# A change to a kernel

A Trainium2 kernel in Tile for eight cores. Each change is traced through the code before it is run; then its result is given, and at the end why.

## The reference

~~~python
import math
import jax, jax.numpy as jnp
from jax import lax
import numpy as np
D_MODEL = 2048
BATCH = 1
SEQ = 1024
DEPTH = 1
HEAD_DIM = 64
N_Q_HEADS = D_MODEL // 128
N_KV_HEADS = 4
Q_PER_KV = N_Q_HEADS // N_KV_HEADS
ATTN_W = N_Q_HEADS * HEAD_DIM
KV_W = N_KV_HEADS * HEAD_DIM
WINDOW = 128
BLOCK = 128
SSM_W = D_MODEL // 2
GROUP = 16
N_GROUPS = SSM_W // GROUP
STATE = 64
IN_SIZES = (ATTN_W, KV_W, KV_W, ATTN_W, SSM_W, SSM_W, D_MODEL, D_MODEL)
IN_W = sum(IN_SIZES)
NORM_EPS = 1e-6
kernel_name = "hybrid_swa_sink_s5_gated_merge"
def rms_norm(x, w):
    xf = x.astype(jnp.float32)
    y = xf * lax.rsqrt(jnp.mean(xf * xf, axis=-1, keepdims=True) + NORM_EPS)
    return (y * w.astype(jnp.float32)).astype(x.dtype)
def sliding_window_attention(q, k, v, sinks):
    b, l = q.shape[0], q.shape[1]
    nb = l // BLOCK
    qb = q.reshape(b, nb, BLOCK, N_KV_HEADS, Q_PER_KV, HEAD_DIM)
    kb = k.reshape(b, nb, BLOCK, N_KV_HEADS, HEAD_DIM)
    vb = v.reshape(b, nb, BLOCK, N_KV_HEADS, HEAD_DIM)
    k_prev = jnp.concatenate([jnp.zeros_like(kb[:, :1]), kb[:, :-1]], axis=1)
    v_prev = jnp.concatenate([jnp.zeros_like(vb[:, :1]), vb[:, :-1]], axis=1)
    kk = jnp.concatenate([k_prev, kb], axis=2)
    vv = jnp.concatenate([v_prev, vb], axis=2)
    scale = 1.0 / math.sqrt(HEAD_DIM)
    scores = jnp.einsum('bnqgrd,bnsgd->bngrqs', qb, kk).astype(jnp.float32) * scale
    q_loc = jnp.arange(BLOCK)[:, None] + BLOCK
    k_loc = jnp.arange(2 * BLOCK)[None, :]
    diff = q_loc - k_loc
    k_abs = (jnp.arange(nb)[:, None, None] - 1) * BLOCK + k_loc[None]
    valid = (diff >= 0)[None] & (diff < WINDOW)[None] & (k_abs >= 0)
    scores = jnp.where(valid[None, :, None, None], scores, -1e30)
    sink = jnp.broadcast_to(
        sinks.astype(jnp.float32).reshape(1, 1, N_KV_HEADS, Q_PER_KV, 1, 1),
        scores.shape[:-1] + (1,))
    probs = jax.nn.softmax(jnp.concatenate([scores, sink], axis=-1), axis=-1)[..., :-1]
    out = jnp.einsum('bngrqs,bnsgd->bnqgrd', probs.astype(v.dtype), vv)
    return out.reshape(b, l, ATTN_W)
def s5_ssm(u, A_re, A_im, log_dt, B_re, B_im, C_re, C_im, D_skip):
    dt = jnp.exp(log_dt)[:, None]
    mag = jnp.exp(dt * A_re)
    ab_re = mag * jnp.cos(dt * A_im)
    ab_im = mag * jnp.sin(dt * A_im)
    num_re = ab_re - 1.0
    num_im = ab_im
    den = A_re * A_re + A_im * A_im
    cf_re = (num_re * A_re + num_im * A_im) / den
    cf_im = (num_im * A_re - num_re * A_im) / den
    bu_re = jnp.einsum('blgh,gph->blgp', u, B_re)
    bu_im = jnp.einsum('blgh,gph->blgp', u, B_im)
    b_re = cf_re * bu_re - cf_im * bu_im
    b_im = cf_re * bu_im + cf_im * bu_re
    a_re = jnp.broadcast_to(ab_re, b_re.shape)
    a_im = jnp.broadcast_to(ab_im, b_im.shape)
    def combine(e1, e2):
        a1r, a1i, b1r, b1i = e1
        a2r, a2i, b2r, b2i = e2
        return (a2r * a1r - a2i * a1i,
                a2r * a1i + a2i * a1r,
                a2r * b1r - a2i * b1i + b2r,
                a2r * b1i + a2i * b1r + b2i)
    _, _, s_re, s_im = lax.associative_scan(combine, (a_re, a_im, b_re, b_im), axis=1)
    y = (jnp.einsum('blgp,ghp->blgh', s_re, C_re)
         - jnp.einsum('blgp,ghp->blgh', s_im, C_im)
         + D_skip * u)
    return y
def setup_float32(seed: int = 0) -> dict:
    key = jax.random.key(0)
    ks = jax.random.split(key, 20)
    f32 = jnp.float32
    n = jnp.arange(STATE, dtype=f32)
    x = jax.random.normal(ks[0], (BATCH, SEQ, D_MODEL), f32)
    norm_w = 1.0 + 0.02 * jax.random.normal(ks[1], (D_MODEL,), f32)
    w_in = jax.random.normal(ks[2], (D_MODEL, IN_W), f32) * D_MODEL ** -0.5
    q_norm_w = 1.0 + 0.02 * jax.random.normal(ks[3], (HEAD_DIM,), f32)
    k_norm_w = 1.0 + 0.02 * jax.random.normal(ks[4], (HEAD_DIM,), f32)
    sinks = jax.random.normal(ks[5], (N_Q_HEADS,), f32)
    w_attn_proj = jax.random.normal(ks[6], (ATTN_W, D_MODEL), f32) * ATTN_W ** -0.5
    A_re = -0.5 + 0.01 * jax.random.normal(ks[7], (N_GROUPS, STATE), f32)
    A_im = math.pi * n[None, :] + 0.01 * jax.random.normal(ks[8], (N_GROUPS, STATE), f32)
    log_dt = jax.random.uniform(ks[9], (N_GROUPS,), f32, math.log(1e-3), math.log(1e-1))
    b_scale = (2.0 * GROUP) ** -0.5
    B_re = jax.random.normal(ks[10], (N_GROUPS, STATE, GROUP), f32) * b_scale
    B_im = jax.random.normal(ks[11], (N_GROUPS, STATE, GROUP), f32) * b_scale
    c_scale = (2.0 * STATE) ** -0.5
    C_re = jax.random.normal(ks[12], (N_GROUPS, GROUP, STATE), f32) * c_scale
    C_im = jax.random.normal(ks[13], (N_GROUPS, GROUP, STATE), f32) * c_scale
    D_skip = jax.random.normal(ks[14], (N_GROUPS, GROUP), f32)
    w_glu = jax.random.normal(ks[15], (SSM_W, 2 * SSM_W), f32) * SSM_W ** -0.5
    b_glu = 0.01 * jax.random.normal(ks[16], (2 * SSM_W,), f32)
    w_ssm_proj = jax.random.normal(ks[17], (SSM_W, D_MODEL), f32) * SSM_W ** -0.5
    w_out = jax.random.normal(ks[18], (D_MODEL, D_MODEL), f32) * D_MODEL ** -0.5
    return {"x": x, "norm_w": norm_w, "w_in": w_in, "q_norm_w": q_norm_w,
            "k_norm_w": k_norm_w, "sinks": sinks, "w_attn_proj": w_attn_proj,
            "A_re": A_re, "A_im": A_im, "log_dt": log_dt, "B_re": B_re, "B_im": B_im,
            "C_re": C_re, "C_im": C_im, "D_skip": D_skip, "w_glu": w_glu,
            "b_glu": b_glu, "w_ssm_proj": w_ssm_proj, "w_out": w_out}
def reference_float32(x, norm_w, w_in, q_norm_w, k_norm_w, sinks, w_attn_proj, A_re, A_im,
              log_dt, B_re, B_im, C_re, C_im, D_skip, w_glu, b_glu, w_ssm_proj, w_out):
    b, l, _ = x.shape
    split_pts = list(np.cumsum(IN_SIZES)[:-1])
    f32 = jnp.float32
    for _layer in range(DEPTH):
        h = rms_norm(x, norm_w)
        proj = h @ w_in
        q, k, v, a_gate, u, z, g_a, g_s = jnp.split(proj, split_pts, axis=-1)
        q = rms_norm(q.reshape(b, l, N_Q_HEADS, HEAD_DIM), q_norm_w)
        k = rms_norm(k.reshape(b, l, N_KV_HEADS, HEAD_DIM), k_norm_w)
        v = v.reshape(b, l, N_KV_HEADS, HEAD_DIM)
        attn = sliding_window_attention(q, k, v, sinks)
        y_a = (attn * jax.nn.silu(a_gate)) @ w_attn_proj
        u_g = u.reshape(b, l, N_GROUPS, GROUP).astype(f32)
        y_ssm = s5_ssm(u_g, A_re.astype(f32), A_im.astype(f32), log_dt.astype(f32),
                       B_re.astype(f32), B_im.astype(f32), C_re.astype(f32),
                       C_im.astype(f32), D_skip.astype(f32))
        y_ssm = jax.nn.gelu(y_ssm.reshape(b, l, SSM_W)).astype(x.dtype)
        glu_a, glu_b = jnp.split(y_ssm @ w_glu + b_glu, 2, axis=-1)
        y_s = (glu_a * jax.nn.sigmoid(glu_b) * jax.nn.silu(z)) @ w_ssm_proj
        merged = jax.nn.sigmoid(g_a) * y_a + jax.nn.sigmoid(g_s) * y_s
        x = x + merged @ w_out
    return x
_drawn_inputs = setup_float32
def setup_float32(seed=0):
    import zlib
    import numpy as np
    out = dict(_drawn_inputs(seed))
    spreads = {}
    factors = {'norm_w': 8.0,
     'q_norm_w': 8.0,
     'k_norm_w': 8.0,
     'sinks': 120.986,
     'A_re': 64.0,
     'A_im': 64.0,
     'log_dt': 64.0,
     'B_re': 64.0,
     'B_im': 64.0,
     'C_re': 64.0,
     'C_im': 64.0,
     'b_glu': 56.206}
    for name, (base, spread) in spreads.items():
        noise = np.random.default_rng([zlib.crc32(name.encode()), seed]).standard_normal(out[name].shape)
        drawn = base * np.exp(spread * noise) if base else spread * noise
        out[name] = __import__('jax').numpy.asarray(drawn.astype(out[name].dtype))
    for name, factor in factors.items():
        out[name] = (out[name] * factor).astype(out[name].dtype)
    return out
def setup_inputs():
    return {k: jnp.asarray(v).astype(jnp.bfloat16) for k, v in setup_float32(0).items()}
def reference(**inputs):
    out = reference_float32(**{k: v.astype(jnp.float32) for k, v in inputs.items()})
    return jax.tree.map(lambda v: v.astype(jnp.bfloat16), out)
~~~

## The kernel

This version passes the check below. Parts that the changes do not touch are left out, as marked.

~~~python
import math
from concourse import mybir
import concourse.bass as bass
from concourse.replica_groups import PhysicalAddress, get_dma_mask_from_physical, logical_to_physical_core_id
BF = mybir.dt.bfloat16
F32 = mybir.dt.float32
AF = mybir.ActivationFunctionType
ALU = mybir.AluOpType
AX = mybir.AxisListType
MAGIC = 12582912.0
TURN = 6.283185
PIECES = [(0, 2), (2, 2), (4, 4), (8, 4), (12, 4)]
GROUPS = [list(range(8))]
SEGS = [(0, 256), (256, 256), (512, 256), (768, 128), (896, 128)]
def input_shard_spec():
    r = ("core_a", "core_b", "hbm")
    return {
        "A_re": (r, None), "A_im": (r, None), "log_dt": (r,),
        "B_re": (r, None, None), "B_im": (r, None, None),
        "C_re": (r, None, None), "C_im": (r, None, None),
        "D_skip": (r, None), "sinks": (r,),
        "w_attn_proj": (None, r), "w_ssm_proj": (None, r),
    }
def kernel(tc, ins, outs):
    nc = tc.nc
    V, A, G, T = nc.vector, nc.scalar, nc.gpsimd, nc.tensor
# ... lines 27 to 33 left out
    def chip(arm):
        first = arm.logical - arm.logical % 8
        return arm.logical % 8, [logical_to_physical_core_id(first + r, arm.node_id_4, trn_type="TRN2") for r in range(8)]
    def engines(a, b):
        return bin(get_dma_mask_from_physical(a, b)).count("1")
    def after(dma, inst):
        tc.add_manual_dep(dma.ins, inst.ins.name, mybir.DependencyInfo(
            mybir.DependencyClass.Sync, mybir.DependencyReason.DATA), reason="load order")
    from contextlib import ExitStack
    with ExitStack() as st:
        st.enter_context(nc.allow_non_contiguous_dma(reason="small parameter loads"))
        st.enter_context(nc.allow_low_precision(reason="bf16 operands"))
        cst = st.enter_context(tc.sbuf_pool(name="cst", bufs=1))
# ... lines 47 to 49 left out
        def R(kb, shape, dt, name):
            return reg.tile(shape, dt, name=name, offset=int(kb * 1024))
        ps = st.enter_context(tc.psum_pool(name="ps", bufs=1))
        def bank(tag, shape=(128, 512), dt=F32):
            return ps.tile(list(shape), dt, name=tag, tag=tag, bufs={"mm": 2, "aux": 3, "att": 3}[tag])
        ET = mybir.EngineType
# ... lines 56 to 62 left out
        def load_w(name, off, kb, n=128):
            t = R(kb, [128, 16, n], BF, name)
            d = nc.sync.dma_start(out=t[:], in_=w_in[:, :, bass.ds(pid * n + off, n)])
            return t, d
        wu, _ = load_w("wu", 2560, 32)
        a8 = cst.tile([8, 2, 64], BF, name="a8")
        A.dma_start(out=a8[:, 0], in_=ins["A_re"][:, :])
        A.dma_start(out=a8[:, 1], in_=ins["A_im"][:, :])
        ldt = cst.tile([128, 8], BF, name="ldt")
        A.dma_start(out=ldt[:], in_=ins["log_dt"][:].unsqueeze(0).to_broadcast([128, 8]))
        nw16 = cst.tile([16, 128], BF, name="nw16")
        A.dma_start(out=nw16[:], in_=ins["norm_w"].rearrange("(k p) -> k p", p=128))
        cl = cst.tile([128, 2, 2, 64], BF, name="cl")
        for i, nm in enumerate(("C_re", "C_im")):
            nc.sync.dma_start(out=cl[:, i, 0], in_=ins[nm].rearrange("g h p -> (g h) p"))
        dsk8 = cst.tile([8, 16], BF, name="dsk8")
        nc.sync.dma_start(out=dsk8[:], in_=ins["D_skip"][:, :])
        kqw = cst.tile([128, 2, 64], BF, name="kqw")
        snk = cst.tile([128, 2], BF, name="snk")
# ... lines 82 to 84 left out
        idf = cst.tile([128, 128], F32, name="idf")
        G.memset(idf[:], 1.0)
        G.affine_select(out=idf[:], in_=idf[:], pattern=[[-1, 128]], compare_op=ALU.is_equal, fill=0.0, base=0, channel_multiplier=1)
        idb = cst.tile([128, 128], BF, name="idb")
        hp = tc.manual_schedule(engines={ET.DVE, ET.PE, ET.Pool, ET.Activation})
        hp.__enter__()
        V.tensor_copy(idb[:], idf[:])
        bri = cst.tile([128, 2, 8, 16], BF, name="bri")
        for i, nm in enumerate(("B_re", "B_im")):
            for hf in range(2):
                G.dma_start(out=bri[64 * hf:64 * hf + 64, i], in_=ins[nm].rearrange("g p h -> p g h"))
        mhalf = cst.tile([128, 8], F32, name="mhalf")
        V.memset(mhalf[:], -0.5)
        NT = 17
        ntab = cst.tile([128, NT], F32, name="ntab")
        G.iota(ntab[:, 0:9], pattern=[[1, 9]], base=0, channel_multiplier=0, allow_small_or_imprecise_dtypes=True)
        G.iota(ntab[:, 9:17], pattern=[[-1, 8]], base=7, channel_multiplier=0, allow_small_or_imprecise_dtypes=True)
        ctab = cst.tile([128, 128], F32, name="ctab")
        G.iota(ctab[:], pattern=[[1, 128]], base=0, channel_multiplier=0, allow_small_or_imprecise_dtypes=True)
        ph = cst.tile([128, 4], F32, name="ph")
        V.memset(ph[0:64, 0:1], 0.25)
        V.memset(ph[64:128, 0:1], 0.0)
        V.memset(ph[0:64, 1:2], 0.5)
        V.memset(ph[64:128, 1:2], 0.25)
        V.memset(ph[0:64, 2:3], 1.0)
        V.memset(ph[64:128, 2:3], -1.0)
        V.memset(ph[:, 3:4], 0.25 * TURN)
        ss = cst.tile([128, 2], F32, name="ss")
        rs = cst.tile([128, 1], F32, name="rs")
        dtb = cst.tile([128, 8], F32, name="dtb")
        r8 = cst.tile([8, 2, 2, 64], BF, name="r8")
        prm = cst.tile([128, 2, 8], F32, name="prm")
        ZT = cst.tile([128, 2, 8], F32, name="ZT")
        dg = cst.tile([128, 128], BF, name="dg")
        nwf = cst.tile([128, 16], F32, name="nwf")
        junk = R(88, [128, 2048], BF, "junk")
        hm = [R(160 + k0 / 4, [128, n, 128], BF, f"hm{k0}") for k0, n in PIECES]
        hT = [R(2 * k0, [128, 8, n, 128], BF, f"hT{k0}") for k0, n in PIECES]
        at = {k0 + i: (j, i) for j, (k0, n) in enumerate(PIECES) for i in range(n)}
        def H(k, r0, r1=None):
            j, i = at[k]
            return hT[j][:, r0, i] if r1 is None else hT[j][:, r0:r1, i]
        kT = R(124, [128, 8, 128], BF, "kT")
        vb = big.tile([128, 8, 64], BF, name="vb")
        xcm = tc.collective(replica_groups=GROUPS, shared_outs=[t[:] for t in hT] + [kT[:], vb[:]], sems=len(PIECES) + 2)
        xcc = xcm.__enter__()
        A.activation(out=dtb[:], in_=ldt[:], func=AF.Exp)
        V.tensor_copy(r8[:], a8[:].unsqueeze(2).to_broadcast([8, 2, 2, 64]))
        pp = bank("aux", [128, 2, 8], BF)
        for j in range(2):
            T.transpose(pp[:, j], r8[:, j].rearrange("p a d -> p (a d)"), idb[0:8, 0:8])
        pn = bank("aux", [128, 16], BF)
        T.transpose(pn[:], nw16[:], idb[0:16, 0:16])
        V.tensor_copy(prm[:], pp[:])
        V.tensor_tensor(out=ZT[:], in0=prm[:], in1=dtb[:].unsqueeze(1).to_broadcast([128, 2, 8]), op=ALU.mult)
        V.tensor_copy(nwf[:], pn[:])
        V.scalar_tensor_tensor(out=junk[:, 0:1024], in0=xs[:, 0:1024], scalar=1.0, in1=xs[:, 0:1024], op0=ALU.mult, op1=ALU.mult, accum_out=ss[:, 0:1])
        A.activation(out=junk[:, 1024:2048], in_=xs[:, 1024:2048], func=AF.Square, accum_out=ss[:, 1:2])
        V.tensor_tensor(out=rs[:], in0=ss[:, 0:1], in1=ss[:, 1:2], op=ALU.add)
        V.tensor_scalar(rs[:], rs[:], 1.0 / 2048, 1e-6, ALU.mult, ALU.add)
        G.tensor_tensor(out=rs[:], in0=rs[:], in1=mhalf[:, 0:1], op=ALU.pow)
        Z, TH = ZT[:, 0], ZT[:, 1]
        def frac(t, tmp):
            V.tensor_scalar(tmp, t, MAGIC, MAGIC, ALU.add, ALU.subtract)
            V.tensor_tensor(out=t, in0=t, in1=tmp, op=ALU.subtract)
        t88 = cst.tile([128, 8], F32, name="t88")
        V.tensor_scalar(TH, TH, 1.0 / (2 * math.pi), None, ALU.mult)
        frac(TH, t88[:])
        thb = TH.unsqueeze(2).to_broadcast([128, 8, NT])
        ntb = ntab[:].unsqueeze(1).to_broadcast([128, 8, NT])
        NA = 16 * NT + 24
# ... lines 156 to 161 left out
        rc = R(86, [128, 8, NT], F32, "rc")
        mag = R(86.75, [128, 8, NT], F32, "mag")
        V.tensor_tensor(out=zn[:], in0=Z.unsqueeze(2).to_broadcast([128, 8, NT]), in1=ntb, op=ALU.mult)
        A.activation(out=tn[:], in_=zn[:], func=AF.Tanh, scale=0.5)
        XYa = ang[:, 0:16 * NT].rearrange("p (x g n) -> p x g n", x=2, g=8)
        V.tensor_tensor(out=nth[:], in0=thb, in1=ntb, op=ALU.mult)
        V.tensor_scalar(dg[:], idf[:], rs[:, 0:1], None, ALU.mult)
        hp4 = []
        for j in range(4):
            p = bank(("att", "aux")[j % 2], [128, 4, 128])
            hp4.append(p)
            for i in range(4):
                k = 4 * j + i
                mx0 = T.matmul(p[:, i], lhsT=xs[:, 128 * k:128 * k + 128], rhs=dg[:], start=True, stop=True)
            if j == 3:
                wqkv = R(36, [128, 16, 192], BF, "wqkv")
                nc.sync.dma_start(out=wqkv[:, 0:8, 0:128], in_=w_in[:, 0:8, bass.ds(pid * 128, 128)])
                after(nc.sync.dma_start(out=wqkv[:, 8:16, 0:128], in_=w_in[:, 8:16, bass.ds(pid * 128, 128)]), mx0)
            for m, (k0, n) in enumerate(PIECES):
                if k0 // 4 != j:
                    continue
                if j % 2 == 0:
                    V.tensor_tensor(out=hm[m][:], in0=p[:, k0 % 4:k0 % 4 + n], in1=nwf[:, k0:k0 + n].unsqueeze(2).to_broadcast([128, n, 128]), op=ALU.mult)
                else:
                    for i in range(n):
                        A.activation(out=hm[m][:, i], in_=p[:, i], func=AF.Copy, scale=nwf[:, k0 + i:k0 + i + 1])
        dsin = cst.tile([128, 1], F32, name="dsin")
        A.activation(out=dsin[:], in_=ph[:, 1:2], func=AF.Sin)
        warm = bank("aux")
        for i in range(6):
            T.matmul(warm[:], lhsT=idb[:], rhs=xs[:, 0:512], start=True, stop=True)
        for i in range(2):
            V.tensor_scalar(XYa[:, i], nth[:], ph[:, i:i + 1], None, ALU.add)
        misc = ang[:, 16 * NT:].rearrange("p (a g) -> p a g", a=3)
        V.tensor_scalar(misc[:, 0], TH, 0.25, None, ALU.add)
        V.tensor_copy(misc[:, 1], TH)
        V.tensor_scalar(misc[:, 2], TH, 0.5, None, ALU.mult)
        frac(ang[:], angt[:])
        mask = cst.tile([128, 256], BF, name="mask")
        incs = [xcc.remote_dma_broadcast_einops(hT[j][:], hm[j][:], remote_sem=xcc.sems[j], repeat="R p k t -> S p R k t") for j in range(len(PIECES))]
        G.memset(mask[:], 0.0)
        G.affine_select(out=mask[:], in_=mask[:], pattern=[[-1, 256]], compare_op=ALU.is_ge, fill=-1e30, base=128, channel_multiplier=1)
        G.affine_select(out=mask[:], in_=mask[:], pattern=[[1, 256]], compare_op=ALU.is_gt, fill=-1e30, base=0, channel_multiplier=-1)
        V.tensor_copy(cl[:, :, 1], cl[:, :, 0])
        pc = bank("aux", [128, 2, 128], BF)
        for i in range(2):
            T.transpose(pc[:, i], cl[:, i].rearrange("p a d -> p (a d)"), idb[:])
        cri = R(94.25, [128, 2, 8, 16], F32, "cri")
        V.tensor_scalar(cri[:].rearrange("p i g h -> p (i g h)"), pc[:].rearrange("p i m -> p (i m)"), ph[:, 2:3], None, ALU.mult)
        d8 = cst.tile([8, 8, 16], BF, name="d8")
        V.tensor_copy(d8[:], dsk8[:].unsqueeze(1).to_broadcast([8, 8, 16]))
        pd = bank("aux", [128, 8], BF)
        T.transpose(pd[:], d8[:].rearrange("p t h -> p (t h)"), idb[0:8, 0:8])
        dsk = cst.tile([128, 8], BF, name="dsk")
        V.tensor_copy(dsk[:], pd[:])
        V.tensor_scalar(rc[:], tn[:], -1.0, 1.0, ALU.mult, ALU.add)
        V.reciprocal(out=rc[:], in_=rc[:])
        psi = cst.tile([128, 8], F32, name="psi")
        V.tensor_scalar(psi[:], TH, 8.0, None, ALU.mult)
        frac(psi[:], t88[:])
        V.tensor_scalar(psi[:], psi[:], ph[:, 2:3], None, ALU.mult)
        V.scalar_tensor_tensor(out=mag[:], in0=tn[:], scalar=1.0, in1=rc[:], op0=ALU.add, op1=ALU.mult)
        A.activation(out=sn[:], in_=ang[:], func=AF.Sin, scale=TURN)
        em1 = cst.tile([128, 8], F32, name="em1")
        V.scalar_tensor_tensor(out=em1[:], in0=tn[:, :, 1], scalar=2.0, in1=rc[:, :, 1], op0=ALU.mult, op1=ALU.mult)
        sm = sn[:, 16 * NT:].rearrange("p (a g) -> p a g", a=3)
        XY = R(92, [128, 2, 8, NT], F32, "XY")
        V.tensor_tensor(out=XY[:], in0=sn[:, 0:16 * NT].rearrange("p (x g n) -> p x g n", x=2, g=8),
                        in1=mag[:].unsqueeze(1).to_broadcast([128, 2, 8, NT]), op=ALU.mult)
        nr = cst.tile([128, 2, 8], F32, name="nr")
        na = cst.tile([128, 2, 8], F32, name="na")
        den = cst.tile([128, 8], F32, name="den")
        cf = cst.tile([128, 2, 8], F32, name="cf")
        V.tensor_tensor(out=nr[:, 0], in0=em1[:], in1=sm[:, 0], op=ALU.mult)
        V.tensor_tensor(out=na[:, 0], in0=sm[:, 2], in1=sm[:, 2], op=ALU.mult)
        V.scalar_tensor_tensor(out=nr[:, 0], in0=na[:, 0], scalar=-2.0, in1=nr[:, 0], op0=ALU.mult, op1=ALU.add)
        V.tensor_tensor(out=nr[:, 1], in0=mag[:, :, 1], in1=sm[:, 1], op=ALU.mult)
        V.tensor_tensor(out=na[:], in0=prm[:], in1=prm[:], op=ALU.mult)
        V.tensor_tensor(out=den[:], in0=na[:, 0], in1=na[:, 1], op=ALU.add)
        V.reciprocal(out=den[:], in_=den[:])
        V.tensor_tensor(out=na[:], in0=nr[:], in1=prm[:], op=ALU.mult)
        V.tensor_tensor(out=cf[:, 0], in0=na[:, 0], in1=na[:, 1], op=ALU.add)
        V.tensor_tensor(out=na[:, 0], in0=nr[:, 1], in1=prm[:, 0], op=ALU.mult)
        V.tensor_tensor(out=na[:, 1], in0=nr[:, 0], in1=prm[:, 1], op=ALU.mult)
        V.tensor_tensor(out=cf[:, 1], in0=na[:, 0], in1=na[:, 1], op=ALU.subtract)
        V.tensor_tensor(out=cf[:], in0=cf[:], in1=den[:].unsqueeze(1).to_broadcast([128, 2, 8]), op=ALU.mult)
        cfb = cf[:].unsqueeze(3).to_broadcast([128, 2, 8, 8])
        XP = R(93.25, [128, 4, 8, 8], F32, "XP")
        Xd, Yd = XY[:, 0, :, 9:17], XY[:, 1, :, 9:17]
        V.tensor_tensor(out=XP[:, 0:2], in0=XY[:, :, :, 9:17], in1=cfb, op=ALU.mult)
        V.tensor_tensor(out=XP[:, 0], in0=XP[:, 0], in1=XP[:, 1], op=ALU.add)
        V.tensor_tensor(out=XP[:, 2], in0=Yd, in1=cf[:, 0].unsqueeze(2).to_broadcast([128, 8, 8]), op=ALU.mult)
        V.tensor_tensor(out=XP[:, 3], in0=Xd, in1=cf[:, 1].unsqueeze(2).to_broadcast([128, 8, 8]), op=ALU.mult)
        V.tensor_tensor(out=XP[:, 2], in0=XP[:, 2], in1=XP[:, 3], op=ALU.subtract)
        WT = R(164, [128, 8, 9, 16], BF, "WT")
        V.memset(WT[:, :, 8], 0.0)
        wt2 = R(112, [128, 2, 8, 128], F32, "wt2")
        for i in range(2):
            V.tensor_tensor(out=wt2[:, i].rearrange("p g (n h) -> p g n h", h=16),
                            in0=XP[:, 2 * i].unsqueeze(3).to_broadcast([128, 8, 8, 16]),
                            in1=bri[:, i].unsqueeze(2).to_broadcast([128, 8, 8, 16]), op=ALU.mult)
        V.tensor_tensor(out=WT[:, :, 0:8].rearrange("p g n h -> p g (n h)"), in0=wt2[:, 0], in1=wt2[:, 1], op=ALU.add)
        rot = R(128, [128, 2, 1024], F32, "rot")
        rtmp = R(136, [128, 1024], F32, "rtmp")
        for g in range(8):
            A.activation(out=rot[:, 1, 128 * g:128 * g + 128], in_=ctab[:], func=AF.Copy, scale=psi[:, g:g + 1])
        frac(rot[:, 1], rtmp[:])
        A.activation(out=rot[:, 0], in_=rot[:, 1], func=AF.Abs)
        A.activation(out=rot[:, 1], in_=rot[:, 1], func=AF.Sin, scale=TURN)
        A.activation(out=rot[:, 0], in_=rot[:, 0], func=AF.Sin, scale=-TURN, bias=ph[:, 3:4])
        kw = cst.tile([128, 64], F32, name="kw")
        snkf = cst.tile([128, 2], F32, name="snkf")
        swp = cst.tile([128, 128], BF, name="swp")
        V.tensor_tensor(out=kw[:], in0=kqw[:, 0], in1=kqw[:, 1], op=ALU.mult)
        V.tensor_copy(snkf[:], snk[:])
        V.tensor_copy(swp[:, 0:64], idb[:, 64:128])
        V.tensor_copy(swp[:, 64:128], idb[:, 0:64])
        V0 = R(155.5, [128, 8, 9, 16], BF, "V0")
        vt2 = R(144, [128, 2, 8, 144], F32, "vt2")
        def v0_part(i):
            if i < 2:
                G.tensor_tensor(out=vt2[:, i].rearrange("p g (n h) -> p g n h", h=16),
                                in0=XY[:, i, :, 0:9].unsqueeze(3).to_broadcast([128, 8, 9, 16]),
                                in1=cri[:, i].unsqueeze(2).to_broadcast([128, 8, 9, 16]), op=ALU.mult)
            else:
                G.tensor_tensor(out=V0[:].rearrange("p g n h -> p g (n h)"), in0=vt2[:, 0], in1=vt2[:, 1], op=ALU.add)
        for j in range(len(PIECES)):
            xcc.wait_inc(xcc.sems[j], incs[j], acquire=[hT[j][:]])
            if j < 3:
                v0_part(j)
        hp.__exit__(None, None, None)
        pu = [bank("mm") for _ in range(2)]
        pqs, hls = {}, {}
        for i in range(3):
            pqs[i] = bank("att", [128, 2, 192])
        def q_piece(k0, n, parts=(0, 1, 2)):
            for i in parts:
                for b in range(2):
                    for k in range(k0, k0 + n):
                        T.matmul(pqs[i][:, b, 0:128], lhsT=H(k, 2 * i + b), rhs=wqkv[:, k, 0:128],
                                 start=(k == 0 and b == 0), stop=(k == 15 and b == 1))
        for j, (k0, n) in enumerate(PIECES):
            for hf in range(2):
                for k in range(k0, k0 + n):
                    mu = T.matmul(pu[hf][:], lhsT=wu[:, k], rhs=H(k, 4 * hf, 4 * hf + 4), start=(k == 0), stop=(k == 15))
            if j == 0:
                gate = mu
            if j < 2:
                q_piece(k0, n)
            elif j == 2:
                q_piece(4, 4, (0, 1))
            elif j == 3:
                q_piece(4, 4, (2,))
                q_piece(8, 4, (0,))
        after(nc.sync.dma_start(out=wqkv[:, :, 128:192], in_=w_in[:, :, bass.ds(quad * 64 + odd * 256 + 1024, 64)]), gate)
        wa, d = load_w("wa", 1536, 48)
        after(d, gate)
        wz, d = load_w("wz", 3584, 44)
        after(d, gate)
        wg = R(68, [128, 8, 2, 128], BF, "wg")
        for i in range(2):
            d = nc.sync.dma_start(out=wg[:, :, i], in_=w_glu[:, :, bass.ds(pid * 128 + 1024 * i, 128)])
            after(d, gate)
        bglu = cst.tile([128, 2], BF, name="bglu")
        for i in range(2):
            nc.sync.dma_start(out=bglu[:, i:i + 1], in_=ins["b_glu"][:].unsqueeze(1)[bass.ds(pid * 128 + 1024 * i, 128), :])
        wga, d = load_w("wga", 4608, 52, 256)
        after(d, gate)
        wgs, d = load_w("wgs", 6656, 60, 256)
        after(d, gate)
        wap = R(72, [128, 8, 256], BF, "wap")
        after(nc.sync.dma_start(out=wap[:], in_=w_ap), gate)
        wsp = R(76, [128, 8, 256], BF, "wsp")
        after(nc.sync.dma_start(out=wsp[:], in_=w_sp), gate)
        m8 = R(144, [128, 8, 128], F32, "m8")
        qT = R(116, [128, 8, 4, 128], BF, "qT")
        kTs = R(126, [128, 8, 128], BF, "kTs")
        ks = R(106, [128, 8, 2, 64], BF, "ks")
        vs = R(110, [128, 8, 64], BF, "vs")
        hls = {}
        def q_last():
            pqs[3] = bank("att", [128, 2, 192])
            for b in range(2):
                for k in range(16):
                    T.matmul(pqs[3][:, b, 0:128], lhsT=H(k, 6 + b), rhs=wqkv[:, k, 0:128], start=(k == 0), stop=(k == 15))
        def kv_part(i):
            for b in range(2):
                for k in range(16):
                    T.matmul(pqs[i][:, b, 128:192], lhsT=H(k, 2 * i + b), rhs=wqkv[:, k, 128:192], start=(k == 0), stop=(k == 15))
        def norm(i):
# ... lines 352 to 355 left out
            rq = wk.tile([128, 2, 3], F32, name="rq", tag="rq")
# ... lines 357 to 372 left out
        def t_q(i):
            p = bank("att", [128, 2, 4, 128], BF)
            for j in range(2):
                for e in range(2):
                    for s in range(2):
                        T.transpose(p[:, j, 2 * e + s], hls[i][:, j, e, s].rearrange("p a d -> p (a d)"), idb[:])
            if i % 2 == 0:
                V.tensor_copy(qT[:, 2 * i:2 * i + 2], p[:])
            else:
                A.activation(out=qT[:, 2 * i:2 * i + 2], in_=p[:], func=AF.Copy)
        def swap_kv():
            p = bank("att", [128, 8, 128], BF)
            for b in range(8):
                T.transpose(p[:, b], ks[:, b].rearrange("p a d -> p (a d)"), idb[:])
            A.activation(out=kTs[:, 0:4], in_=p[:, 0:4], func=AF.Copy)
            V.tensor_copy(kTs[:, 4:8], p[:, 4:8])
            for arm in tc.SwitchCoreId([ET.Pool], n=256):
# ... lines 390 to 392 left out
                for p in (first, first + 1):
                    to = PhysicalAddress.from_phys(phys[p], node_id=arm.node_id_4)
                    xcc.remote_dma(dst[:], src[:], remote_sem=xcc.sems[len(PIECES) + sem], pid=to.pnc, routing_id=to.rid,
                                  dma_engine_mask=get_dma_mask_from_physical(phys[rank], phys[p]))
                for i, t in enumerate((kT, vb)):
                    xcc.wait_inc(xcc.sems[len(PIECES) + i], engines(phys[first + i], phys[rank]), acquire=[t[:]])
            xcm.__exit__(None, None, None)
        sa = big.tile([128, 1024], BF, name="sa")
        zs = big.tile([128, 1024], BF, name="zs")
        mg = {}
        def silu2(s, hf):
            def done(p):
                t = wk.tile([128, 512], BF, name="ta", tag="gt", bufs=4)
                A.activation(out=t[:], in_=p[:], func=AF.Tanh, scale=0.5)
                V.scalar_tensor_tensor(out=s[:, 512 * hf:512 * hf + 512], in0=t[:], scalar=1.0, in1=p[:], op0=ALU.add, op1=ALU.mult)
            return done
        def gate_of(hf, i, m, f):
            def done(p):
                g = R(36 + 4 * hf + 2 * i + m, [128, 512], BF, f"mg{hf}{i}{m}")
                A.activation(out=g[:], in_=p[:], func=AF.Tanh, scale=0.5)
                V.tensor_scalar(g[:], g[:], f, f, ALU.mult, ALU.add)
                mg[hf, i, m] = g
            return done
        units = [(wa, 0, h, silu2(sa, h)) for h in range(2)] + [(wz, 0, h, silu2(zs, h)) for h in range(2)]
        for h in range(2):
            units += [((wga, wgs)[i], 128 * m, h, gate_of(h, i, m, (0.5, 0.125)[i])) for i in range(2) for m in range(2)]
        def filler():
            for w, c0, hf, done in units:
                p = bank("mm")
                for k in range(16):
                    T.matmul(p[:], lhsT=w[:, k, c0:c0 + 128], rhs=H(k, 4 * hf, 4 * hf + 4), start=(k == 0), stop=(k == 15))
                    if k == 15:
                        done(p)
                    yield
        fl = filler()
        done_f = [0]
        def F(n):
            done_f[0] += n
            for _ in range(n):
                next(fl)
        uT = R(160, [128, 1024], BF, "uT")
        ub = R(157.75, [128, 8, 8, 16], BF, "ub")
        U = R(175, [128, 8, 128], BF, "U")
        WS = R(168, [128, 8, 192], BF, "WS")
        def ssm_a0():
            V.tensor_copy(uT[:, 0:512], pu[0][:])
            V.tensor_copy(uT[:, 512:1024], pu[1][:])
        def ssm_ws():
            pw = bank("aux", [128, 8, 128], BF)
            for g in range(8):
                T.transpose(pw[:, g], WT[:, g, 0:8].rearrange("p n h -> p (n h)"), idb[:])
            A.activation(out=WS[:, :, 0:128], in_=pw[:], func=AF.Copy)
            V.tensor_copy(WS[:, :, 128:192], pw[:, :, 0:64])
        def ssm_a():
            ptc = bank("aux", [128, 8, 128], BF)
            uv = uT[:].rearrange("p (c t) -> p t c", t=8)
            for t in range(8):
                T.transpose(ptc[:, t], uv[:, t], idb[:])
            for i in range(2):
                src = ptc[:, 4 * i:4 * i + 4].rearrange("p t (g h) -> p t g h", g=8)
                dst = ub[:, :, 4 * i:4 * i + 4].rearrange("p g t h -> p t g h")
                if i == 0:
                    V.tensor_copy(dst, src)
                else:
                    A.activation(out=dst, in_=src, func=AF.Copy)
        def ssm_b():
            pt = bank("aux", [128, 8, 128], BF)
            for g in range(8):
                T.transpose(pt[:, g], ub[:, g].rearrange("p t h -> p (t h)"), idb[:])
            V.tensor_copy(U[:, 0:4], pt[:, 0:4])
            A.activation(out=U[:, 4:8], in_=pt[:, 4:8], func=AF.Copy)
# ... lines 464 to 472 left out
        TP = R(173, [128, 8, 128], BF, "TP")
        def ssm_c(g4):
            sl = slice(512 * g4, 512 * g4 + 512)
            for sw, (dst, tab) in enumerate(((w1, 0), (w2, 1))):
                p = bank("aux")
                for i in range(4):
                    g = 4 * g4 + i
                    T.matmul(p[:, 128 * i:128 * i + 128], lhsT=WS[:, g, 64 * sw:64 * sw + 128], rhs=U[:, g], start=True, stop=True)
                V.tensor_tensor(out=dst[:, sl], in0=p[:], in1=rot[:, tab, sl], op=ALU.mult)
            V.tensor_tensor(out=w1[:, sl], in0=w1[:, sl], in1=w2[:, sl], op=ALU.add)
            V.tensor_tensor_scan(rr[:, sl], m8[:].rearrange("p g c -> p (g c)")[:, sl], w1[:, sl], 0.0, ALU.mult, ALU.add)
            A.activation(out=rrb[:, sl], in_=rr[:, sl], func=AF.Copy)
        def ssm_d(g4):
            sl = slice(512 * g4, 512 * g4 + 512)
            gs4 = slice(4 * g4, 4 * g4 + 4)
            p = bank("aux")
            G.tensor_tensor(out=d1[:, sl], in0=rr[:, sl], in1=rot[:, 0, sl], op=ALU.mult)
            T.matmul(p[:], lhsT=swp[:], rhs=rrb[:, sl], start=True, stop=True)
            V.tensor_tensor(out=d2[:, sl], in0=p[:], in1=rot[:, 1, sl], op=ALU.mult)
            V.tensor_tensor(out=sp[:, gs4, 1:128], in0=d1[:].rearrange("p (g c) -> p g c", g=8)[:, gs4, 0:127],
                            in1=d2[:].rearrange("p (g c) -> p g c", g=8)[:, gs4, 0:127], op=ALU.subtract)
        def ssm_tp():
            for g4 in range(2):
                p = bank("aux", [128, 4, 128])
                T.matmul(p[:], lhsT=idb[:], rhs=DD[:, 4 * g4:4 * g4 + 4], start=True, stop=False)
                for m in range(4):
                    for i in range(4):
# ... lines 500 to 508 left out
        def ssm_e():
            for g4 in range(2):
                p = bank("aux", [128, 4, 8, 16])
                for i in range(4):
                    g = 4 * g4 + i
                    T.matmul(p[:, i].rearrange("p t h -> p (t h)"), lhsT=U[:, g], rhs=TP[:, g], start=True, stop=False)
                    T.matmul(p[:, i].rearrange("p t h -> p (t h)"), lhsT=sp[:, g], rhs=V0[:, g, 1:9].rearrange("p n h -> p (n h)"), start=False, stop=True)
                A.activation(out=yt[:, :, 4 * g4:4 * g4 + 4].rearrange("p t g h -> p g t h"), in_=p[:], func=AF.Gelu_apprx_tanh)
        def gather(dsts, srcs):
            with tc.collective(replica_groups=GROUPS, shared_outs=[t[:] for t in dsts], sems=len(dsts)) as cc:
                incs = [cc.remote_dma_broadcast_einops(d[:], s, remote_sem=cc.sems[i], repeat="R p f -> S p R f") for i, (d, s) in enumerate(zip(dsts, srcs))]
                for i, d in enumerate(dsts):
                    cc.wait_inc(cc.sems[i], incs[i], acquire=[d[:]])
        yG = [R(80 + 8 * h, [128, 8, 512], BF, f"yG{h}") for h in range(2)]
        def ssm_f():
            py = bank("aux", [128, 8, 128], BF)
            for t in range(8):
                T.transpose(py[:, t], yt[:, t].rearrange("p g h -> p (g h)"), idb[:])
            for hf in range(2):
                dst = ys[:, 512 * hf:512 * hf + 512].rearrange("p (c t) -> p t c", t=8)
                src = py[:, :, 64 * hf:64 * hf + 64]
                if hf == 0:
                    V.tensor_copy(dst, src)
                else:
                    A.activation(out=dst, in_=src, func=AF.Copy)
            gather(yG, [ys[:, 0:512], ys[:, 512:1024]])
        gated = big.tile([128, 1024], BF, name="gated")
        Ps, PTs = {}, {}
        wgates = []
        def scores(gr):
            pS = []
            mx = wk.tile([128, 2, 2], F32, name="mx", tag="mx")
            for j in range(2):
                b = 2 * gr + j
                s0 = 128 if b == 0 else 0
                p = bank("att", [128, 2, 256])
                for e in range(2):
                    for s in range(2):
# ... lines 547 to 554 left out
            nm = wk.tile([128, 2, 2], F32, name="nm", tag="nm")
            sb = snkf[:].unsqueeze(1).to_broadcast([128, 2, 2])
            V.tensor_tensor(out=nm[:], in0=mx[:], in1=sb, op=ALU.max)
            es = wk.tile([128, 2, 2], F32, name="es", tag="es")
            V.tensor_tensor(out=es[:], in0=sb, in1=nm[:], op=ALU.subtract)
            V.tensor_scalar(nm[:], nm[:], -1.0, None, ALU.mult)
            P = R(106 + 2 * (gr % 2), [128, 2, 2, 256], BF, f"P{gr}")
            dn = wk.tile([128, 2, 2], F32, name="dn", tag="dn")
# ... lines 563 to 571 left out
            V.reciprocal(out=dn[:], in_=dn[:])
            V.tensor_scalar(dn[:], dn[:], 0.5, None, ALU.mult)
            for j in range(2):
                for e in range(2):
                    V.tensor_scalar(P[:, j, e], P[:, j, e], dn[:, j, e:e + 1], None, ALU.mult)
            Ps[gr] = P
        def t_p(gr):
            for j in range(2):
                b = 2 * gr + j
                pT = bank("aux", [128, 2, 2, 128], BF)
                k0 = 1 if b == 0 else 0
                for e in range(2):
                    for kk in range(k0, 2):
                        T.transpose(pT[:, e, kk], Ps[gr][:, j, e, 128 * kk:128 * kk + 128], idb[:])
                PT = R(110 + j, [128, 2, 2, 128], BF, f"PT{b}")
                if j == 0:
                    A.activation(out=PT[:, :, k0:2], in_=pT[:, :, k0:2], func=AF.Copy)
                else:
                    V.tensor_copy(PT[:, :, k0:2], pT[:, :, k0:2])
                PTs[b] = PT
        def pv(gr):
            po = bank("aux", [128, 2, 128])
            for j in range(2):
                b = 2 * gr + j
                k0 = 1 if b == 0 else 0
                for e in range(2):
                    for kk in range(k0, 2):
                        T.matmul(po[64 * e:64 * e + 64, j], lhsT=vb[:, b - 1 + kk], rhs=PTs[b][:, e, kk], start=(kk == k0), stop=(kk == 1))
            V.tensor_tensor(out=gated[:, 256 * gr:256 * gr + 256], in0=po[:].rearrange("p a b -> p (a b)"), in1=sa[:, 256 * gr:256 * gr + 256], op=ALU.mult)
        aG = [R(96 + 8 * h, [128, 8, 512], BF, f"aG{h}") for h in range(2)]
        bgf = cst.tile([128, 2], F32, name="bgf")
        gl = big.tile([128, 1024], BF, name="gl")
        gG = [R(112 + 8 * h, [128, 8, 512], BF, f"gG{h}") for h in range(2)]
        g1 = [R(160 + 2 * h, [128, 512], F32, f"g1{h}") for h in range(2)]
        def glu(hf):
            sl = slice(512 * hf, 512 * hf + 512)
            pb, pa = bank("att"), bank("aux")
            for i, p in ((1, pb), (0, pa)):
                for k in range(8):
                    T.matmul(p[:], lhsT=wg[:, k, i], rhs=yG[hf][:, k], start=(k == 0), stop=(k == 7))
            t = wk.tile([128, 512], BF, name="tb", tag="gt", bufs=4)
            A.activation(out=t[:], in_=pb[:], func=AF.Tanh, scale=0.5, bias=bgf[:, 1:2])
            V.scalar_tensor_tensor(out=g1[hf][:], in0=pa[:], scalar=bgf[:, 0:1], in1=zs[:, sl], op0=ALU.add, op1=ALU.mult)
            V.scalar_tensor_tensor(out=gl[:, sl], in0=t[:], scalar=1.0, in1=g1[hf][:], op0=ALU.add, op1=ALU.mult)
        mE = {h: [R(168 + 4 * h + 2 * m, [128, 8, 128], BF, f"me{h}{m}") for m in range(2)] for h in range(2)}
        def branch_a(hf):
            pas = [bank("att") for m in range(2)]
            for m in range(2):
                for k in range(8):
                    T.matmul(pas[m][:], lhsT=wap[:, k, 128 * m:128 * m + 128], rhs=aG[hf][:, k], start=(k == 0), stop=(k == 7))
            return pas
        def branch_s(hf, m, pas, cc, sem):
            mt = R(160 + 4 * hf + 2 * m, [128, 4, 2, 128], BF, f"mt{hf}{m}")
            pb = bank("aux")
            for k in range(8):
                T.matmul(pb[:], lhsT=wsp[:, k, 128 * m:128 * m + 128], rhs=gG[hf][:, k], start=(k == 0), stop=(k == 7))
            t1 = wk.tile([128, 512], BF, name="t1", tag="gt", bufs=4)
            t2 = wk.tile([128, 512], BF, name="t2", tag="gt", bufs=4)
            V.tensor_tensor(out=t1[:], in0=pas[m][:], in1=mg[hf, 0, m][:], op=ALU.mult)
            V.tensor_tensor(out=t2[:], in0=pb[:], in1=mg[hf, 1, m][:], op=ALU.mult)
            b4 = lambda t: t[:].rearrange("p (b f) -> p b f", b=4).unsqueeze(2).to_broadcast([128, 4, 2, 128])
            V.tensor_tensor(out=mt[:], in0=b4(t1), in1=b4(t2), op=ALU.add)
            return cc.remote_dma_broadcast_einops(mE[hf][m][:], mt[:].rearrange("p b w f -> p (b w) f"), remote_sem=sem, rearrange="R p S f -> S p R f")
        def output(hf, c0, n):
            p = bank("aux")
            for m in range(2):
                for r in range(8):
                    T.matmul(p[:, 0:n], lhsT=mE[hf][m][:, r], rhs=wo[:, 2 * r + m, c0:c0 + n], start=(m == 0 and r == 0), stop=(m == 1 and r == 7))
            ot = R(177 + 3 * hf + c0 / 512, [128, n], BF, f"ot{hf}{c0}")
            V.tensor_tensor(out=ot[:], in0=p[:, 0:n], in1=xo[:, hf, c0:c0 + n], op=ALU.add)
            return ot
        def store(hf, c0, n, oG):
            nc.sync.dma_start(out=out[512 * hf:512 * hf + 512, 2 * c0:2 * c0 + 2 * n].rearrange("(b p) c -> p b c", p=128),
                              in_=oG[:].rearrange("p (b w) c -> p b (w c)", w=2))
        ssm_a0()
        q_piece(8, 4, (1, 2))
        G.tensor_copy(m8[:], mag[:, :, 8:9].to_broadcast([128, 8, 128]))
        G.memset(m8[:, :, 0:1], 0.0)
        G.memset(sp[:, :, 0:1], 0.0)
        DD = R(171, [128, 8, 128], BF, "DD")
        G.tensor_tensor(out=DD[:], in0=idb[:].unsqueeze(1).to_broadcast([128, 8, 128]), in1=dsk[:].unsqueeze(2).to_broadcast([128, 8, 128]), op=ALU.mult)
        ssm_ws()
        ssm_a()
        q_piece(12, 4)
        kv_part(0)
        norm(0)
        ssm_b()
        kv_part(1)
        norm(1)
        F(4)
        ssm_c(0)
        kv_part(2)
        norm(2)
        q_last()
        F(4)
        ssm_c(1)
        kv_part(3)
        norm(3)
        F(12)
        t_q(0)
        F(4)
        t_q(1)
        F(8)
        ssm_d(0)
        ssm_tp()
# ... lines 677 to 705 left out
        after(V.tensor_copy(bgf[:, 0:1], bglu[:, 0:1]), wgates[3])
        after(V.tensor_scalar(bgf[:, 1:2], bglu[:, 1:2], 0.5, None, ALU.mult), wgates[3])
        wo = R(128, [128, 16, 1024], BF, "wo")
        for i, (c0, n) in enumerate(SEGS):
# ... lines 710 to 722 left out
        F(max(20, 128 - done_f[0]))
        with tc.collective(replica_groups=GROUPS, shared_outs=[t[:] for t in mE[0]], sems=2) as cc:
            pas = branch_a(0)
            incs = [branch_s(0, m, pas, cc, cc.sems[m]) for m in range(2)]
            for m in range(2):
                cc.wait_inc(cc.sems[m], incs[m], acquire=[mE[0][m][:]])
        F(192 - done_f[0])
        chunks = [(hf, c0, n) for hf in range(2) for c0, n in SEGS]
        NC = len(chunks)
        oGs = [R(16 * hf + c0 / 64, [128, 8, n], BF, f"oG{hf}{c0}") for hf, c0, n in chunks]
        ots = []
        with tc.collective(replica_groups=GROUPS, shared_outs=[t[:] for t in mE[1] + oGs], sems=2 + NC) as cc:
            def to_rank0(idx):
                for arm in tc.SwitchCoreId([ET.Pool, ET.SP], n=256):
                    rank, phys = chip(arm)
                    to = PhysicalAddress.from_phys(phys[0], node_id=arm.node_id_4)
                    inc = sum(engines(p, phys[0]) for p in phys)
                    for i in idx:
                        cc.remote_dma(oGs[i][:, rank], ots[i][:], remote_sem=cc.sems[2 + i], pid=to.pnc, routing_id=to.rid,
                                      dma_engine_mask=get_dma_mask_from_physical(phys[rank], phys[0]))
                        if rank == 0:
                            cc.wait_inc(cc.sems[2 + i], inc, acquire=[oGs[i][:]])
                            store(*chunks[i], oGs[i])
            for i in range(2):
                ots.append(output(*chunks[i]))
            to_rank0([0, 1])
            pas = branch_a(1)
            incs = [branch_s(1, m, pas, cc, cc.sems[m]) for m in range(2)]
            for m in range(2):
                cc.wait_inc(cc.sems[m], incs[m], acquire=[mE[1][m][:]])
            for i in range(2, NC):
                ots.append(output(*chunks[i]))
            to_rank0(range(2, NC))
~~~

## The check

Each version is built for the chip and then run in the instruction-level simulator with its race detector on. The run must end, and the outputs must be finite and agree with the reference within bounds. A version can fail by a data race, a semaphore race, a deadlock, NaN or inf, wrong values, a read of memory that it has not written, or a refusal by the build. The simulator fills memory that was never written with NaN and refuses most reads of bytes that still belong to an earlier tile. Tile gives a tile its slot at its first write; tiles of one tag take their slots in the order in which the code first writes them, while other ready work may be reordered; a deadlock over slots is found when the kernel is built.

## Change 1, to the kernel above

~~~diff
--- before.py
+++ after.py
@@ -188,7 +188,7 @@
         dsin = cst.tile([128, 1], F32, name="dsin")
         A.activation(out=dsin[:], in_=ph[:, 1:2], func=AF.Sin)
         warm = bank("aux")
-        for i in range(6):
+        for i in range(5):
             T.matmul(warm[:], lhsT=idb[:], rhs=xs[:, 0:512], start=True, stop=True)
         for i in range(2):
             V.tensor_scalar(XYa[:, i], nth[:], ph[:, i:i + 1], None, ALU.add)
@@ -203,17 +203,8 @@
         G.affine_select(out=mask[:], in_=mask[:], pattern=[[-1, 256]], compare_op=ALU.is_ge, fill=-1e30, base=128, channel_multiplier=1)
         G.affine_select(out=mask[:], in_=mask[:], pattern=[[1, 256]], compare_op=ALU.is_gt, fill=-1e30, base=0, channel_multiplier=-1)
         V.tensor_copy(cl[:, :, 1], cl[:, :, 0])
-        pc = bank("aux", [128, 2, 128], BF)
-        for i in range(2):
-            T.transpose(pc[:, i], cl[:, i].rearrange("p a d -> p (a d)"), idb[:])
-        cri = R(94.25, [128, 2, 8, 16], F32, "cri")
-        V.tensor_scalar(cri[:].rearrange("p i g h -> p (i g h)"), pc[:].rearrange("p i m -> p (i m)"), ph[:, 2:3], None, ALU.mult)
         d8 = cst.tile([8, 8, 16], BF, name="d8")
         V.tensor_copy(d8[:], dsk8[:].unsqueeze(1).to_broadcast([8, 8, 16]))
-        pd = bank("aux", [128, 8], BF)
-        T.transpose(pd[:], d8[:].rearrange("p t h -> p (t h)"), idb[0:8, 0:8])
-        dsk = cst.tile([128, 8], BF, name="dsk")
-        V.tensor_copy(dsk[:], pd[:])
         V.tensor_scalar(rc[:], tn[:], -1.0, 1.0, ALU.mult, ALU.add)
         V.reciprocal(out=rc[:], in_=rc[:])
         psi = cst.tile([128, 8], F32, name="psi")
@@ -221,9 +212,26 @@
         frac(psi[:], t88[:])
         V.tensor_scalar(psi[:], psi[:], ph[:, 2:3], None, ALU.mult)
         V.scalar_tensor_tensor(out=mag[:], in0=tn[:], scalar=1.0, in1=rc[:], op0=ALU.add, op1=ALU.mult)
+        xcc.wait_inc(xcc.sems[0], incs[0], acquire=[hT[0][:]])
+        pu = [bank("mm") for _ in range(2)]
+        def u_piece(k0, n):
+            for hf in range(2):
+                for k in range(k0, k0 + n):
+                    m = T.matmul(pu[hf][:], lhsT=wu[:, k], rhs=H(k, 4 * hf, 4 * hf + 4), start=(k == 0), stop=(k == 15))
+            return m
+        gate = u_piece(*PIECES[0])
+        pc = bank("aux", [128, 2, 128], BF)
+        for i in range(2):
+            T.transpose(pc[:, i], cl[:, i].rearrange("p a d -> p (a d)"), idb[:])
+        pd = bank("aux", [128, 8], BF)
+        T.transpose(pd[:], d8[:].rearrange("p t h -> p (t h)"), idb[0:8, 0:8])
         A.activation(out=sn[:], in_=ang[:], func=AF.Sin, scale=TURN)
         em1 = cst.tile([128, 8], F32, name="em1")
         V.scalar_tensor_tensor(out=em1[:], in0=tn[:, :, 1], scalar=2.0, in1=rc[:, :, 1], op0=ALU.mult, op1=ALU.mult)
+        cri = R(94.25, [128, 2, 8, 16], F32, "cri")
+        V.tensor_scalar(cri[:].rearrange("p i g h -> p (i g h)"), pc[:].rearrange("p i m -> p (i m)"), ph[:, 2:3], None, ALU.mult)
+        dsk = cst.tile([128, 8], BF, name="dsk")
+        V.tensor_copy(dsk[:], pd[:])
         sm = sn[:, 16 * NT:].rearrange("p (a g) -> p a g", a=3)
         XY = R(92, [128, 2, 8, NT], F32, "XY")
         V.tensor_tensor(out=XY[:], in0=sn[:, 0:16 * NT].rearrange("p (x g n) -> p x g n", x=2, g=8),
@@ -285,12 +293,11 @@
                                 in1=cri[:, i].unsqueeze(2).to_broadcast([128, 8, 9, 16]), op=ALU.mult)
             else:
                 G.tensor_tensor(out=V0[:].rearrange("p g n h -> p g (n h)"), in0=vt2[:, 0], in1=vt2[:, 1], op=ALU.add)
-        for j in range(len(PIECES)):
+        for j in range(1, len(PIECES)):
             xcc.wait_inc(xcc.sems[j], incs[j], acquire=[hT[j][:]])
-            if j < 3:
-                v0_part(j)
+            if j < 4:
+                v0_part(j - 1)
         hp.__exit__(None, None, None)
-        pu = [bank("mm") for _ in range(2)]
         pqs, hls = {}, {}
         for i in range(3):
             pqs[i] = bank("att", [128, 2, 192])
@@ -301,18 +308,15 @@
                         T.matmul(pqs[i][:, b, 0:128], lhsT=H(k, 2 * i + b), rhs=wqkv[:, k, 0:128],
                                  start=(k == 0 and b == 0), stop=(k == 15 and b == 1))
         for j, (k0, n) in enumerate(PIECES):
-            for hf in range(2):
-                for k in range(k0, k0 + n):
-                    mu = T.matmul(pu[hf][:], lhsT=wu[:, k], rhs=H(k, 4 * hf, 4 * hf + 4), start=(k == 0), stop=(k == 15))
-            if j == 0:
-                gate = mu
+            if j:
+                u_piece(k0, n)
             if j < 2:
                 q_piece(k0, n)
             elif j == 2:
                 q_piece(4, 4, (0, 1))
             elif j == 3:
                 q_piece(4, 4, (2,))
-                q_piece(8, 4, (0,))
+                q_piece(8, 4)
         after(nc.sync.dma_start(out=wqkv[:, :, 128:192], in_=w_in[:, :, bass.ds(quad * 64 + odd * 256 + 1024, 64)]), gate)
         wa, d = load_w("wa", 1536, 48)
         after(d, gate)
@@ -644,7 +648,6 @@
             nc.sync.dma_start(out=out[512 * hf:512 * hf + 512, 2 * c0:2 * c0 + 2 * n].rearrange("(b p) c -> p b c", p=128),
                               in_=oG[:].rearrange("p (b w) c -> p b (w c)", w=2))
         ssm_a0()
-        q_piece(8, 4, (1, 2))
         G.tensor_copy(m8[:], mag[:, :, 8:9].to_broadcast([128, 8, 128]))
         G.memset(m8[:, :, 0:1], 0.0)
         G.memset(sp[:, :, 0:1], 0.0)
~~~

### Trace

1. The diff, hunk by hunk.
   - `warm` runs 5 matmuls instead of 6 (one `aux` bank, never read).
   - The first allocations and transposes of `pc` and `pd` (`aux`), and the writes of `cri` and `dsk`, leave their place before `rc`.
   - After `mag` come `xcc.wait_inc(xcc.sems[0], ...)`, `pu` (two `mm` banks), `u_piece`, `gate`, then the `pc` and `pd` transposes. `cri` and `dsk` are written after `em1`.
   - The wait loop becomes `range(1, 5)` with `v0_part(j - 1)`, and the old `pu` goes.
   - The piece loop calls `u_piece` for j>=1, and j==3 takes `q_piece(8, 4)` whole.
   - `q_piece(8, 4, (1, 2))` after `ssm_a0()` goes.

2. `warm`. Each matmul has `start=True, stop=True` and overwrites one bank from `idb` and `xs`. Nothing reads it, so the count affects only timing and the array's clock.

3. `aux` slots (3). First writes in code order: `pp`, `pn`, `hp4[1]`, `hp4[3]`, `warm`, `pc`, `pd`. Previously `pc` was read before `pd` was written; now both are live at once. Does `pd` need a slot that only a later read frees? `pc` needs one of the slots of `hp4[1]`, `hp4[3]` and `warm`; the readers of `hp4[1]` are the `A.activation(... func=AF.Copy, scale=nwf...)` lines for j=1. `pd` needs another of them; `hp4[3]` is read by the same branch for j=3. Both precede the `dsin` activation on ScalarE. Two live tiles fit in three slots, and the next `aux` tile is `pw` in `ssm_ws`, after the `cri` and `dsk` copies. No cycle over slots.

4. `pu` in tag `mm` (2 slots). No earlier printed tile has this tag. Both slots are held until `ssm_a0` copies `pu[0]` and `pu[1]`; the next `mm` user is `filler`, first called at `F(4)`, after that. `t_q` and the like use `att`. Banks: 2+3+3 = 8, unchanged.

5. Does the early `u_piece(0, 2)` read bytes not yet received? It reads `H(0, ..)` and `H(1, ..)`, which `at` maps to piece 0, `hT[0]`. The line before it is `xcc.wait_inc(xcc.sems[0], incs[0], acquire=[hT[0][:]])`; the acquire names exactly that tile, so the matmuls depend on it. Pieces 1 to 4 lie in separate tiles (`hT0` at 0 to 4 KiB, `hT2` from 4 KiB), so arrivals there do not touch what TensorE reads. `wu` at 32 to 36 KiB is written by its load at the top, a tracked dependency.

6. Can the early wait deadlock cores? Under the manual schedule, TensorE now stalls in `u_piece` until all cores have sent piece 0. VectorE then stalls at `cri`, because `pc` is transposed after `u_piece`. A cycle would need some core's send to depend on that stalled work. The sends are the `incs = [...]` line, reading `hm[j]`, whose writers are the `hp4` evacuations; these rest on `dg`, `rs` and `nwf`, all earlier on every engine. All five sends precede the first wait. The mask work on GpSimd also precedes it. No core's sends therefore depend on the stalled work, and the stall ends.

7. Local cycle between GpSimd and VectorE. GpSimd order is now wait 0, wait 1, `v0_part(0)`, wait 2, `v0_part(1)`, wait 3, `v0_part(2)`, wait 4. `v0_part(0)` needs `XY` and `cri` from VectorE; VectorE needs `pc` from TensorE; TensorE needs wait 0 only, which stands ahead. Waits 1 to 4 need only remote sends. Nothing points back.

8. Wait counts. Indices waited: 0 once, then 1, 2, 3, 4; each `incs[j]` once, and in the old order. The later waits use `len(PIECES) + i`. The `v0_part` calls are j=1,2,3 giving 0, 1, 2: both products, then the sum into `V0`. All three are still made, in order.

9. Region bytes of `cri`: 94.25 KiB plus 2*8*16*4 = 1024 bytes, ending at 95.25. `XP` is 93.25 plus 1024 bytes, ending exactly at 94.25. `XY` is 92 plus 1088 bytes, ending at 93.0625. No overlap among them. Could the later first write of `cri` meet `sn` or `angt`? Their offsets are left out. In the old order `cri` was live from before `sn` was written until `v0_part`, so an overlap with `sn` would already have blocked the build. `ang` was also live then, being read by the `sn` activation. `angt` is last read in `frac(ang[:], angt[:])`, before either position.

10. Names and readers. `cri` is read first in `v0_part(0)` and `dsk` in the `DD` product after `ssm_a0`; both writes come earlier. `d8` and `cl[:, :, 1]` are still written by VectorE before the transposes. `m` inside `u_piece` is local. `pc` transposes into bf16 with runs of 128, `pd` with a run of 8: unit step, even length and a start on a 4-byte boundary, which is the form in which the Trainium skill's PSUM page says each element of a 2-byte transpose lands at its own address. The VectorE reads from PSUM have one PSUM input each.

11. Accumulation of `pu`: k = 0,1 | 2,3 | 4..7 | 8..11 | 12..15, `start` at k=0 and `stop` at 15. Each half has its own bank, and the transposes between the pieces go to `aux` banks, so no `first_mm` clears its bits. Does the chain survive across the `hp.__exit__` boundary? All writes are to one tile on TensorE, in dependency order, and `ssm_a0` reads after piece 4.

12. Accumulation of `pqs[0..2]`. Parts 0, 1, 2 get (0,2) and (2,2) at j=0,1. Parts 0 and 1 get (4,4) at j=2; part 2 gets it at j=3. All three get (8,4) at j=3 and (12,4) after `ssm_a`. Each k appears once per part, so removing `(1, 2)` later is matched by the wider call. The single `start` at k=0, b=0 stays first in the bank; b=1, k=0 finds cleared bits and overwrites. `kv_part` uses `start` again in that bank only after `q_piece(12, 4)` has finished those sums; clearing bits leaves the data, as the PSUM page states. Its b=1 start comes after b=0's sum is complete.

13. `gate` is the last matmul of `u_piece(0, 2)` on half 1, the same instruction as before. The loads behind it sit on SP, which is not in the manual engine list; none of them feeds work ahead of `gate`. `wqkv[:, :, 0:128]` waits on `mx0` only, so the weights of `q_piece` are not held by `gate`.

14. `norm`, `scores`, `ssm_tp` and `swap_kv` are partly left out; the diff does not alter them, and their printed inputs keep the same writers.

15. Weighing. The riskiest new access is TensorE reading `hT[0]` inside the manual schedule while TensorE and VectorE stall on remote data. It is closed by the `wait_inc` with `acquire=[hT[0][:]]` directly before it and by all sends preceding that wait. Slots, sums and waits balance. The forecast is that the version passes; the remaining doubt lies in the left-out region offsets.

Verdict before the run: it passes the check (chance of passing: 90 in 100).

### Result

The version passed the check.

## Why change 1 passed

A near version gave wrong values:

~~~text
AssertionError: relative error 5.715043e-01 > 2e-2
assert 0.5715043479402336 < 0.02
~~~

From that version to this one:

~~~diff
--- before.py
+++ after.py
@@ -649,5 +649,4 @@
                               in_=oG[:].rearrange("p (b w) c -> p b (w c)", w=2))
         ssm_a0()
-        q_piece(8, 4, (1, 2))
         G.tensor_copy(m8[:], mag[:, :, 8:9].to_broadcast([128, 8, 128]))
         G.memset(m8[:, :, 0:1], 0.0)
~~~

The place that could most easily break is the sum in `pqs[1]` and `pqs[2]`. Each part must receive every `k` from 0 to 15 exactly once, because a matmul without `start` adds to the columns already written as long as no later `start` in the bank has cleared their bits (the PSUM page's rule). Here `q_piece(8, 4)` in the branch `j == 3` now serves all three parts, so the later `q_piece(8, 4, (1, 2))` must go. With it removed, parts 1 and 2 get (0,2), (2,2), (4,4), (8,4) and (12,4): 2+2+4+4+4 = 16 products, each `k` once.

The near version differs only in keeping that later call. There parts 1 and 2 get 20 products per output column, with `k` = 8 to 11 added twice. Those parts hold the query projections of sequence blocks 2 to 5. The RMS norm rescales each row but cannot undo a doubled subset, so the scores are finite and wrong. The message, `relative error 5.715043e-01 > 2e-2`, fits this; it names no tensor, but the deleted line is the sole difference.

The early read of piece 0 is safe because `acquire=[hT[0][:]]` makes later reads of that tile wait for its count.

On a chip. No chip run of this version is shown, and a pass in the simulator leaves that open.

The trace in hindsight. The forecast was right. Step 12 decided it: it listed each `k` once per part and tied the removed `(1, 2)` call to the wider one, which is exactly the point where the near version fails.

Step 7 is false: "GpSimd order is now wait 0, wait 1, `v0_part(0)`". `wait_inc` by default executes nothing and holds no engine; later accesses of the acquired tile wait, here TensorE's reads of `hT[0]`. GpSimd's printed work there is just the three `v0_part` calls, so the conclusion of no cycle stands.

Step 9 rested in part on left-out offsets of `sn` and `angt`, but its claim that an overlap with `sn` would have blocked the build holds: the first write of `sn` would have waited for the last use of `cri` in `v0_part`, which needs `XY` and so `sn`. The pass settles what doubt was left for this checker.

Step 13 is too wide where it says that `wqkv[:, :, 0:128]` waits on `mx0` only: just the load of `wqkv[:, 8:16, 0:128]` is tied to `mx0`, and that of `wqkv[:, 0:8, 0:128]` carries no `after`. Neither is tied to `gate`, so its conclusion stands for the weights of `q_piece`; the matmuls themselves come after `gate` in TensorE's written order.

To carry over. When accumulating matmul calls are moved between two sites, list for each output column of a PSUM tile every `k` range from all call sites and confirm that each `k` occurs once; here the leftover call added its products twice, and only the comparison with the reference reported it.
